# A change to a kernel

A Trainium2 kernel in Tile for eight cores. Each change is traced through the code before it is run; then its result is given, and at the end why.

## The inputs

From the reference program:

~~~python
D_MODEL = 1024
BATCH = 1
SEQ = 1024
DEPTH = 1
HEAD_DIM = 64
A_GROUPS = 12
A_WIDTH = A_GROUPS * HEAD_DIM
A_CHUNK = 128
B_BLOCKS = 12
B_WIDTH = 768
B_BLOCK_DIM = B_WIDTH // B_BLOCKS
B_CONV = 4
RG_C = 8.0
C_HEADS = 12
C_WIDTH = C_HEADS * HEAD_DIM
C_CONFIGS = ((128, 1), (512, 4), (2048, 16))
ATT_BLOCK = 128
N_BUCKETS = 32
MAX_DISTANCE = 2048
N_BRANCH = 3
D_FF = 2816
FFN_CONV = 3
EPS = 1e-6
NEG_INF = -1e30
IN_COLS = 2 * A_WIDTH + 2 * B_WIDTH + 3 * C_WIDTH + N_BRANCH * D_MODEL
kernel_name = "hybrid_gated_parallel_mixers"
_first_inputs = setup_float32
~~~

The reference program's inputs, by name, type and shape, before any split over the cores:

~~~text
x: bfloat16 [1, 1024, 1024]
c: bfloat16 [1, 1024]
w_ada: bfloat16 [1, 1024, 6144]
b_ada: bfloat16 [1, 6144]
norm1: bfloat16 [1, 1024]
w_in: bfloat16 [1, 1024, 8448]
a_ln: bfloat16 [1, 768]
a_ws: bfloat16 [1, 12, 128, 128]
a_bs: bfloat16 [1, 12, 128]
b_conv_w: bfloat16 [1, 4, 768]
b_conv_b: bfloat16 [1, 768]
b_wa: bfloat16 [1, 12, 64, 64]
b_ba: bfloat16 [1, 768]
b_wx: bfloat16 [1, 12, 64, 64]
b_bx: bfloat16 [1, 768]
b_lam: bfloat16 [1, 768]
rel_table: bfloat16 [32, 12]
p_a: bfloat16 [1, 768, 1024]
p_b: bfloat16 [1, 768, 1024]
p_c: bfloat16 [1, 768, 1024]
w_out: bfloat16 [1, 1024, 1024]
norm2: bfloat16 [1, 1024]
f_wgate: bfloat16 [1, 1024, 2816]
f_wup: bfloat16 [1, 1024, 2816]
f_conv_w: bfloat16 [1, 3, 2816]
f_conv_b: bfloat16 [1, 2816]
f_wdown: bfloat16 [1, 2816, 1024]
final_norm: bfloat16 [1024]
~~~

## The kernel

This version passes the check below. Parts that the changes do not touch are left out, as marked.

~~~python
import math
import numpy as np
import ml_dtypes
import concourse.bass as bass
from concourse import mybir
BF = mybir.dt.bfloat16
F32 = mybir.dt.float32
AF = mybir.ActivationFunctionType
OP = mybir.AluOpType
C8 = ("core_a", "core_b", "hbm")
GROUPS = [list(range(8))]
EPS = 1e-6
U_LEN = 1152
def input_shard_spec():
    return {
        "x": (None, C8, None),
        "f_wgate": (None, None, C8),
        "f_wup": (None, None, C8),
        "f_conv_w": (None, None, C8),
        "f_conv_b": (None, C8),
    }
def _bucket(dist):
    max_exact = 16
    d = np.maximum(dist, 1).astype(np.float32)
    large = max_exact + (np.log(d / max_exact) / np.log(2048 / max_exact) * 16).astype(np.int32)
    large = np.minimum(large, 31)
    return np.where(dist < max_exact, dist, large).astype(np.int32)
# ... lines 28 to 42 left out
    ident = np.eye(128, dtype=np.float32)
# ... lines 44 to 51 left out
def kernel(tc, ins, outs):
# ... lines 53 to 56 left out
    u_d = nc.dram_tensor("u_scratch", [2, U_LEN], F32)
    x = ins["x"]
    out = outs[0]
    w_in = ins["w_in"][0].rearrange("(k p) n -> p k n", p=128)
    w_ada = ins["w_ada"][0].rearrange("(p j) n -> p j n", j=8)
    g = nc.gpsimd
    sy = nc.sync
    def after(dma, on):
        tc.add_manual_dep(dma.ins, on.ins.name, mybir.DependencyInfo(mybir.DependencyClass.Sync, mybir.DependencyReason.DATA), reason="hold back")
        return dma
    def bcast(dst, src, name, **pat):
        with tc.collective(replica_groups=GROUPS, shared_outs=[dst], sems=1, stream=name) as cc:
            (recv,) = cc.sems
            n = cc.remote_dma_broadcast_einops(dst, src, remote_sem=recv, **pat)
            cc.wait_inc(recv, n, acquire=[dst])
            return cc.last_trigger
    def a2a(dst, src, name):
        pat = "R p S f -> S p R f" if len(dst.shape) == 3 else "R p S b f -> S p R b f"
        return bcast(dst, src, name, rearrange=pat)
    def ag(dst, src, name):
        pat = "R p f -> S p R f" if len(dst.shape) == 3 else "R p b f -> S p R b f"
        return bcast(dst, src, name, repeat=pat)
    with tc.sbuf_pool(name="pers", bufs=1) as pers, \
# ... lines 80 to 83 left out
        def mm_tile(shape=(128, 512), dt=F32):
            return psm.tile(list(shape), dt, name="mm", tag="mm")
        def big_tile(shape, dt=F32):
            return pss.tile(list(shape), dt, name="sps", tag="s")
        tcount = [0]
        def t_tile(shape, dt=F32, i=None):
            if i is None:
                tcount[0] += 1
                i = tcount[0] % 2
            return pst.tile(list(shape), dt, name="tps", tag=f"t{i}")
        xo = pers.tile([128, 1024], BF, name="xo")
        sy.dma_start(xo[:], x[0, :, :])
        con = pers.tile([128, 512], BF, name="con")
        sy.dma_start(con[:], main_d[:, :])
        cT = pers.tile([128, 8], BF, name="cT")
        nc.scalar.dma_start(cT[:], ins["c"][:, :].rearrange("o (p j) -> p (o j)", j=8))
        ident, tri, ones, flip = (con[:, i * 128:(i + 1) * 128] for i in range(4))
        vra = pers.tile([32, 128], BF, name="vra")
        vr = pers.tile([32, 128], BF, name="vr")
        nc.vector.memset(vra[:], 0.0)
        nc.vector.memset(vr[:], 0.0)
        nc.scalar.dma_start(vra[0:8, :], ins["norm1"][0].rearrange("(k p) -> k p", p=128))
        pidS = nc.sync.partition_id()
        hpS = pidS % 6
        bs = pers.tile([12, 128], BF, name="bs")
        vr2 = pers.tile([4, 384], BF, name="vr2")
        nc.vector.memset(vr2[:], 0.0)
        ind = pers.tile([12, 768], BF, name="ind")
# ... lines 112 to 115 left out
        mhalf = pers.tile([128, 8], F32, name="mhalf")
        nc.vector.memset(mhalf[:], -0.5)
        epsc = pers.tile([128, 1], F32, name="epsc")
        nc.vector.memset(epsc[:], EPS)
        vca = pers.tile([128, 32], F32, name="vca")
        vc = pers.tile([128, 32], F32, name="vc")
        vf = pers.tile([128, 3, 4], F32, name="vf")
        adaL = pers.tile([128, 6], F32, name="adaL")
        ada1 = pers.tile([128, 8, 2], F32, name="ada1")
        ada2 = pers.tile([128, 8, 4], F32, name="ada2")
# ... lines 126 to 128 left out
        s1 = pers.tile([128, 8], F32, name="s1")
        s2 = pers.tile([128, 8], F32, name="s2")
        g1h = pers.tile([128, 8], F32, name="g1h")
        sp4 = pers.tile([128, 2], F32, name="sp4")
        hb = pers.tile([128, 2], F32, name="hb")
        xTo = pers.tile([128, 8, 128], F32, name="xTo")
        wsT = pers.tile([128, 12, 128], BF, name="wsT")
        BB = pers.tile([128, 2, 1024], F32, name="BB", tag="BB")
        relx = pers.tile([36, 2], BF, name="relx")
        wab = pers.tile([128, 2, 128], BF, name="wab")
        aln = pers.tile([128, 768], BF, name="aln")
        qz = pers.tile([128, 2, 1024], BF, name="qz", tag="QZ")
        wpf = pers.tile([128, 3 * 6 * 1024], BF, name="wpf")
        wp = wpf[:].rearrange("p (b k n) -> p b k n", b=3, k=6)
        wo = pers.tile([128, 8, 1024], BF, name="wo", tag="WO")
        wg = pers.tile([128, 8, 352], BF, name="wg")
        wu = pers.tile([128, 8, 352], BF, name="wu")
        bdst = pers.tile([128, 8, 128], BF, name="bdst")
        cdst = pers.tile([128, 8, 128], BF, name="cdst")
        tr = pers.tile([128, 2, 1024], F32, name="tr", tag="TM")
        vln = pers.tile([128, 768], BF, name="vln")
        oa = pers.tile([128, 768], BF, name="oa")
        oT = pers.tile([128, 2, 6, 128], BF, name="oT")
        st6 = pers.tile([128, 2, 6], F32, name="st6")
        mv = pers.tile([128, 2], F32, name="mv")
        ra = pers.tile([128, 1], F32, name="ra")
        x0 = pers.tile([128, 1], F32, name="x0")
        nc.vector.memset(relx[:], 1.0)
        nc.vector.memset(wab[:], 0.0)
        nc.vector.memset(qz[64:128, 0, :], 0.0)
        nc.vector.memset(qz[0:64, 1, :], 0.0)
        with tc.sbuf_pool(name="ph1", bufs=1) as ph1:
            xnT = ph1.tile([128, 8, 1024], BF, name="xnT")
            wB = [ph1.tile([128, 8, 128], BF, name=f"wB{j}", tag=f"wB{j}") for j in range(4)]
            wT = ph1.tile([128, 8, 320], BF, name="wT")
            wG = ph1.tile([128, 8, 384], BF, name="wG")
            wsn = ph1.tile([128, 12, 128], BF, name="wsn")
            cond = ph1.tile([128, 8], BF, name="cond")
            with tc.sbuf_pool(name="ph0", bufs=1) as ph0:
                wada = ph0.tile([128, 8, 256], BF, name="wada")
                sy.dma_start(wada[:], w_ada[:, :, bass.ds(pidS * 256, 256)])
                xA = [ph0.tile([128, 8, 4, 128], BF, name=f"xA{i}") for i in range(2)]
                def load_b(j):
                    return sy.dma_start(wB[j][:], w_in[:, :, bass.ds(hpS * 128 + 1536 + 768 * j, 128)])
                sy.dma_start(vra[8:10, :], ins["b_ada"][:, bass.ds(pidS * 256, 256)].rearrange("o (s c) -> (o s) c", c=128))
                load_b(0)
                sy.dma_start(vr[22:26, :], ins["b_conv_w"][0, :, bass.ds(hpS * 128, 128)])
                for i, nm in enumerate(("b_conv_b", "b_ba", "b_bx", "b_lam")):
                    sy.dma_start(vr[26 + i:27 + i, :], ins[nm][:, bass.ds(hpS * 128, 128)])
                sy.dma_start(vr[18:22, :], ins["b_ada"][:, bass.ds(pidS * 512 + 2048, 512)].rearrange("o (s c) -> (o s) c", c=128))
                sy.dma_start(relx[0:32, :], ins["rel_table"][:, bass.ds(hpS * 2, 2)])
                for w, nm in enumerate(("b_wa", "b_wx")):
                    for j in range(2):
                        sy.dma_start(wab[64 * j:64 * j + 64, w, 64 * j:64 * j + 64],
                                     ins[nm][0, bass.ds(hpS * 2 + j, 1), :, :].rearrange("o i j -> i (o j)"))
                nc.scalar.preload_act_table_set("natural_log_exp_and_others")
                junk = ph0.tile([128, 1024], BF, name="junk")
                ssq = ph0.tile([128, 4], F32, name="ssq")
# ... lines 187 to 191 left out
                th = ph0.tile([128, 8], F32, name="th")
                nc.vector.tensor_scalar(th[:], cT[:], -80.0, None, op0=OP.max)
                nc.scalar.activation(th[:], th[:], AF.Exp, scale=-1.0)
                xs = ph0.tile([128, 1024], BF, name="xs")
# ... lines 196 to 199 left out
                xT = ph0.tile([128, 8, 128], BF, name="xT")
# ... lines 201 to 225 left out
                nc.vector.scalar_tensor_tensor(s1[:], SC1, 1.0, vca[:, 0:8], op0=OP.add, op1=OP.mult)
                last = trig[1]
                side = pers.tile([36, U_LEN], BF, name="side", tag="AD")
                after(load_b(2), trig[0])
                after(sy.dma_start(side[:], side_d[:, 0:U_LEN]), last)
                after(load_b(3), last)
                after(load_b(1), last)
                for i, col in enumerate((pidS * 96, pidS * 96 + 768)):
                    after(sy.dma_start(wT[:, :, 96 * i:96 * i + 96], w_in[:, :, bass.ds(col, 96)]), last)
                after(sy.dma_start(wT[:, :, 192:320], w_in[:, :, bass.ds(hpS * 128 + 4608, 128)]), last)
                def wpart(b, hf):
                    nm = ("p_a", "p_b", "p_c")[b]
                    return lambda: sy.dma_start(wp[:, b, 3 * hf:3 * hf + 3], ins[nm][0].rearrange("(k p) n -> p k n", p=128)[:, 3 * hf:3 * hf + 3])
                def wopart(hf):
                    return lambda: sy.dma_start(wo[:, 4 * hf:4 * hf + 4], ins["w_out"][0].rearrange("(k p) n -> p k n", p=128)[:, 4 * hf:4 * hf + 4])
                wada2 = []
                def load_ada2():
                    for j in range(4):
                        wada2.append(ph1.tile([128, 2, 512], BF, name=f"wadb{j}", tag=f"wB{j}"))
                        d = sy.dma_start(wada2[j][:], w_ada[:, 2 * j:2 * j + 2, bass.ds(pidS * 512 + 2048, 512)])
                    return d
                after(sy.dma_start(wG[:], w_in[:, :, bass.ds(pidS * 384 + 5376, 384)]), last)
                after(sy.dma_start(wsn[:], ins["a_ws"][0].rearrange("g t s -> t g s")), last)
                after(sy.dma_start(bs[:], ins["a_bs"][0]), last)
                after(sy.dma_start(ind[:], side_d[0:12, U_LEN:]), last)
                loads = [
                    lambda: sy.dma_start(aln[:], ins["a_ln"][0:1, :].broadcast_to([128, 768])),
                ] + [wpart(0, 0), wpart(0, 1), load_ada2] + [wpart(b, hf) for b in (1, 2) for hf in range(2)] + [wopart(0), wopart(1)] + [
                    lambda: sy.dma_start(wg[:], ins["f_wgate"][0].rearrange("(k p) n -> p k n", p=128)),
                    lambda: sy.dma_start(wu[:], ins["f_wup"][0].rearrange("(k p) n -> p k n", p=128)),
                ]
                def more(inst, n=1):
                    for _ in range(n):
                        if loads:
                            after(loads.pop(0)(), inst)
                def modulate(k):
                    src = xA[k // 4][:, :, k % 4, :]
                    dst = xnT[:, k, :].rearrange("p (r t) -> p r t", t=128)
                    if k % 4 == 2:
                        nc.scalar.activation(dst, src, AF.Identity, bias=SH1[:, k:k + 1], scale=s1[:, k:k + 1])
                    else:
                        nc.vector.tensor_scalar(dst, src, s1[:, k:k + 1], SH1[:, k:k + 1], op0=OP.mult, op1=OP.add)
                us = pers.tile([2, U_LEN], F32, name="us", tag="GD")
                mx = ph1
                def proj(w, n):
                    ps = mm_tile()
                    for k in range(8):
                        nc.tensor.matmul(ps[:], lhsT=w[:, k, :], rhs=xnT[:, k, n * 512:(n + 1) * 512], start=k == 0, stop=k == 7)
                    return ps
                xp = mx.tile([128, 3 + 1024], BF, name="xp")
# ... lines 276 to 292 left out
                lm = ph0.tile([128, 4], F32, name="lm")
                nc.vector.tensor_scalar(lm[:, 0:1], vc[:, 29:30], -1.0, 0.0, op0=OP.mult, op1=OP.max)
                nc.vector.scalar_tensor_tensor(lm[:, 1:2], lm[:, 0:1], 2.0, vc[:, 29:30], op0=OP.mult, op1=OP.add)
                nc.scalar.activation(lm[:, 2:3], lm[:, 1:2], AF.Exp, scale=-1.0)
                nc.scalar.activation(lm[:, 3:4], lm[:, 2:3], AF.Ln, bias=1.0)
                nc.vector.tensor_tensor(lm[:, 0:1], lm[:, 0:1], lm[:, 3:4], op=OP.add)
                nc.vector.tensor_scalar(sp4[:, 0:1], lm[:, 0:1], 4.0, None, op0=OP.mult)
                nc.vector.tensor_scalar(sp4[:, 1:2], lm[:, 0:1], -4.0, None, op0=OP.mult)
                nc.vector.tensor_scalar(hb[:], vc[:, 27:29], 0.5, None, op0=OP.mult)
                nc.scalar.preload_act_table_set("exp_and_others")
            with tc.sbuf_pool(name="mix", bufs=1, reuse_waits="tile") as mx:
                xb = mx.tile([128, 1024], BF, name="xb")
                c1 = mx.tile([128, 1024], F32, name="c1")
                av = mx.tile([128, 1024], F32, name="av")
                c2, xi = tr[:, 0, :], tr[:, 1, :]
                kT = mx.tile([128, 1024], BF, name="kT")
                gb = mx.tile([128, 1024], BF, name="gb")
                asrc = mx.tile([128, 8, 192], BF, name="asrc")
                vv = mx.tile([128, 8, 2, 65], BF, name="vv")
                bsrc = mx.tile([128, 8, 128], BF, name="bsrc")
                csrc = mx.tile([128, 8, 128], BF, name="csrc")
                gsrc = mx.tile([128, 8, 3, 128], BF, name="gsrc")
                nc.vector.memset(vv[:, :, :, 64:65], 1.0)
                nc.vector.tensor_scalar(c1[:], xp[:, 3:1027], vc[:, 25:26], vc[:, 26:27], op0=OP.mult, op1=OP.add)
                nc.vector.scalar_tensor_tensor(c1[:], xp[:, 2:1026], vc[:, 24:25], c1[:], op0=OP.mult, op1=OP.add)
                nc.vector.scalar_tensor_tensor(c1[:], xp[:, 1:1025], vc[:, 23:24], c1[:], op0=OP.mult, op1=OP.add)
                nc.vector.scalar_tensor_tensor(xb[:], xp[:, 0:1024], vc[:, 22:23], c1[:], op0=OP.mult, op1=OP.add)
                for n in range(2):
                    ps = proj(wB[2], n)
                    sl = slice(n * 512, (n + 1) * 512)
                    for h in range(2):
                        r_ = slice(64 * h, 64 * h + 64)
                        dst = qz[r_, h, sl].rearrange("p (b t) -> p b t", t=128)[:, :, ::-1]
                        src = ps[r_, :].rearrange("p (b t) -> p b t", t=128)
                        nc.scalar.activation(dst, src, AF.Copy, scale=-0.125)
                ps = proj(wB[3], 0)
                i_ = nc.scalar.activation(kT[:, 0:512], ps[:], AF.Copy)
                more(i_)
                def table(n):
                    ups = t_tile((2, 384))
                    nc.tensor.matmul(ups[:], lhsT=relx[:], rhs=side[:, n * 384:(n + 1) * 384], start=True, stop=True)
                    nc.vector.tensor_scalar(us[:, n * 384:(n + 1) * 384], ups[:], -1.0, None, op0=OP.mult)
# ... lines 335 to 339 left out
                for w in range(2):
                    ps = big_tile((128, 1024))
                    for n in range(2):
                        nc.tensor.matmul(ps[:, n * 512:(n + 1) * 512], lhsT=wab[:, w, :], rhs=xb[:, n * 512:(n + 1) * 512], start=True, stop=True)
                    nc.scalar.activation(tr[:, w, :], ps[:], AF.Tanh, bias=hb[:, w:w + 1], scale=0.5)
                table(2)
                nc.scalar.activation(av[:], tr[:, 0, :], AF.Exp, bias=sp4[:, 1:2], scale=sp4[:, 1:2])
                nc.scalar.activation(c2, tr[:, 0, :], AF.Tanh, bias=sp4[:, 0:1], scale=sp4[:, 0:1])
                nc.scalar.preload_act_table_set("sqrt_and_others")
                nc.vector.scalar_tensor_tensor(xi, tr[:, 1, :], 1.0, xb[:], op0=OP.add, op1=OP.mult)
                nc.vector.tensor_tensor(c1[:], av[:], av[:], op=OP.mult)
                nc.vector.scalar_tensor_tensor(c1[:], c1[:], 1.0, c2, op0=OP.add, op1=OP.mult)
                g.dma_start(u_d[:, :], us[:])
                for h in range(2):
                    g.dma_start(BB[:, h, :], bass.AP(u_d, h * U_LEN, [[1, 128], [1, 1024]]))
                def gate(b, n, chunk):
                    ps = mm_tile()
                    for k in range(8):
                        nc.tensor.matmul(ps[:], lhsT=wG[:, k, b * 128:(b + 1) * 128], rhs=xnT[:, k, n * 512:(n + 1) * 512], start=k == 0, stop=k == 7)
                        if chunk and k % 2 == 1 and k < 7:
                            yield .53
                    more(nc.scalar.activation(gsrc[:, 4 * n:4 * n + 4, b, :], ps[:].rearrange("p (s t) -> p s t", t=128), AF.Tanh, scale=0.5))
                    yield .53
                nc.scalar.activation(c1[:], c1[:], AF.Sqrt)
                nc.scalar.preload_act_table_set("gelu_apprx_tanh_and_others")
                adst = pers.tile([128, 8, 192], BF, name="adst", tag="AD")
                gdst = pers.tile([128, 8, 3, 128], BF, name="gdst", tag="GD")
                gflat = gdst[:].rearrange("p r j t -> p (r j) t")
                list(gate(0, 0, False))
                nc.vector.tensor_copy(x0[:], xi[:, 0:1])
                nc.vector.scalar_tensor_tensor(xi, c1[:], 0.5, xi, op0=OP.mult, op1=OP.mult)
                nc.vector.tensor_scalar(xi[:, 0:1], x0[:], 0.5, None, op0=OP.mult)
                nc.vector.tensor_tensor_scan(c1[:], av[:], xi, 0.0, op0=OP.mult, op1=OP.add)
                gps_ = big_tile((128, 1024))
                for n in range(2):
                    for k in range(8):
                        nc.tensor.matmul(gps_[:, n * 512:(n + 1) * 512], lhsT=wB[1][:, k, :], rhs=xnT[:, k, n * 512:(n + 1) * 512], start=k == 0, stop=k == 7)
                i_ = nc.scalar.activation(gb[:], gps_[:], AF.Gelu_apprx_tanh)
                more(i_, 2)
                nc.vector.tensor_tensor(bsrc[:].rearrange("p s t -> p (s t)"), c1[:], gb[:], op=OP.mult)
                a2a(bdst[:], bsrc[:], "B")
                SP_, PB, PT, ST, OPS = {}, {}, {}, {}, {}
                at = tc.sbuf_pool(name="att", bufs=2)
                with at as at:
                    def S(qb):
                        w = (qb + 1) * 128
                        for h in range(2):
                            sps = SP_[h] = big_tile((128, 1024))
                            for n in range(0, w, 512):
                                e = min(n + 512, w)
                                nc.tensor.matmul(sps[:, n:e], lhsT=qz[:, h, qb * 128:(qb + 1) * 128], rhs=kT[:, n:e], start=True, stop=True)
                    SBT = {}
                    def TT(qb, h):
                        w = (qb + 1) * 128
                        if h == 0:
                            ST[qb] = at.tile([128, 4], F32, name="st")
                        sb = SBT[h] = at.tile([128, 1024], F32, name="sb")
                        nc.vector.tensor_tensor_reduce(sb[:, 0:w], SP_[h][:, 0:w], BB[:, h, 896 - qb * 128:1024], 1.0, 3e38, OP.add, OP.min, ST[qb][:, h:h + 1])
                    def E(qb, h):
                        w = (qb + 1) * 128
                        pb = PB[h] = at.tile([128, 1024], BF, name=f"pb{h}", bufs=1)
                        return nc.scalar.activation(pb[:, 0:w], SBT[h][:, 0:w], AF.Exp, bias=ST[qb][:, h:h + 1], scale=-1.0)
                    def T(qb, h):
                        w = (qb + 1) * 128
                        tps = t_tile((128, 1024), BF, h)
                        for kb in range(qb + 1):
                            nc.tensor.transpose(tps[:, kb * 128:(kb + 1) * 128], PB[h][:, kb * 128:(kb + 1) * 128], ident)
                        pt = PT[h] = at.tile([128, 1024], BF, name=f"pt{h}", bufs=1)
                        if h == 0:
                            nc.scalar.activation(pt[:, 0:w], tps[:, 0:w], AF.Copy)
                        else:
                            nc.vector.tensor_copy(pt[:, 0:w], tps[:, 0:w])
                    def PV(qb):
                        ops = t_tile((128, 2, 65), F32, 0)
                        for h in range(2):
                            for kb in range(qb + 1):
                                nc.tensor.matmul(ops[:, h, :], lhsT=PT[h][:, kb * 128:(kb + 1) * 128], rhs=vv[:, kb, h, :], start=kb == 0, stop=kb == qb)
                        nc.vector.reciprocal(ST[qb][:, 2:4], ops[:, :, 64])
                        nc.vector.tensor_tensor(csrc[:, qb, :].rearrange("p (h e) -> p h e", h=2), ops[:, :, 0:64],
                                                ST[qb][:, 2:4].unsqueeze(2).broadcast_to([128, 2, 64]), op=OP.mult)
                    tm2 = []
                    sh2 = pers.tile([128, 8, 2], BF, name="sh2")
                    sh2f = pers.tile([128, 8], F32, name="sh2f")
                    bgu = pers.tile([128, 3, 2], F32, name="bgu")
                    gbias = pers.tile([128, 3], F32, name="gbias")
                    wsum = pers.tile([128, 3], F32, name="wsum")
                    fd = pers.tile([128, 8, 128], BF, name="fd")
                    def filler():
                        yield from gate(0, 1, True)
                        yield from gate(1, 0, True)
                        def ln():
                            for i in range(2):
                                nc.vector.bn_stats(st6[:, i, :], adst[:, 4 * i:4 * i + 4, 96:192])
                                if i == 1:
                                    nc.vector.bn_aggr(mv[:], st6[:].rearrange("p a b -> p (a b)"))
                                    nc.vector.tensor_scalar(ra[:], mv[:, 1:2], EPS, None, op0=OP.add)
                                    g.tensor_tensor(ra[:], ra[:], mhalf[:, 0:1], op=OP.pow)
                                yield
                            nc.vector.tensor_scalar(vln[:].rearrange("p (r c) -> p r c", c=96), adst[:, :, 96:192], mv[:, 0:1], ra[:], op0=OP.subtract, op1=OP.mult)
                            yield
                            nc.vector.tensor_tensor(vln[:], vln[:], aln[:], op=OP.mult)
                        steps = ln()
                        for b, n in ((1, 1), (2, 0), (2, 1)):
                            for i, cost in enumerate(gate(b, n, True)):
                                if i == 1 or (i == 3 and b == 2):
                                    next(steps, None)
                                yield cost
                        a2a(gdst[:], gsrc[:], "G")
                        for q in range(2):
                            ps = mm_tile((128, 768), BF)
                            for i in range(6):
                                nc.tensor.transpose(ps[:, i * 128:(i + 1) * 128], wsn[:, q * 6 + i, :], ident)
                            nc.vector.tensor_tensor(wsT[:, q * 6:q * 6 + 6, :], ps[:].rearrange("p (g t) -> p g t", t=128),
                                                    tri.unsqueeze(1).broadcast_to([128, 6, 128]), op=OP.mult)
                            yield .4
                        aps2 = mm_tile((128, 8))
                        for s in range(4):
                            for j in range(8):
# ... lines 458 to 461 left out
                        for i in range(2):
                            ps = mm_tile((128, 384))
                            nc.tensor.matmul(ps[:], lhsT=bs[:], rhs=ind[:, i * 384:(i + 1) * 384], start=True, stop=False)
                            for gg in range(6):
                                gi = i * 6 + gg
                                nc.tensor.matmul(ps[:, gg * 64:(gg + 1) * 64], lhsT=wsT[:, gi, :], rhs=vln[:, gi * 64:(gi + 1) * 64], start=False, stop=gg == 5)
                            nc.vector.tensor_tensor(oa[:, i * 384:(i + 1) * 384].rearrange("p (r c) -> p r c", c=96), ps[:].rearrange("p (r c) -> p r c", c=96), adst[:, 4 * i:4 * i + 4, 0:96], op=OP.mult)
                            yield .5
                        mgt = pers.tile([128, 2, 8, 128], F32, name="mgt", tag="TM")
                        tm2.append(mgt)
                        for b in (1, 0):
                            src = oT[:, 0] if b == 0 else bdst[:]
                            for c in range(4):
                                sl = slice(2 * c, 2 * c + 2)
                                ps = mm_tile((128, 2, 128))
                                for m in range(2):
                                    for k in range(6):
                                        nc.tensor.matmul(ps[:, m, :], lhsT=wp[:, b, k, (2 * c + m) * 128:(2 * c + m + 1) * 128], rhs=src[:, k, :], start=k == 0, stop=k == 5)
                                nc.vector.scalar_tensor_tensor(mgt[:, b, sl, :], gflat[:, 8 * b + 2 * c:8 * b + 2 * c + 2, :], 1.0, ps[:], op0=OP.add, op1=OP.mult)
                                if b == 0:
                                    g.tensor_tensor(mgt[:, 0, sl, :], mgt[:, 0, sl, :], mgt[:, 1, sl, :], op=OP.add)
                                yield .8
                                if b == 0 and c == 2:
                                    nc.vector.tensor_copy(sh2[:, :, 0], SH2)
                                    nc.vector.tensor_tensor(sh2f[:], SH2, sh2[:, :, 0], op=OP.subtract)
                                    nc.vector.tensor_copy(sh2[:, :, 1], sh2f[:])
                                    nc.vector.tensor_scalar(g1h[:], G1, 0.5, None, op0=OP.mult)
                                    nc.vector.scalar_tensor_tensor(s2[:], SC2, 1.0, vc[:, 8:16], op0=OP.add, op1=OP.mult)
                                    nc.vector.tensor_tensor(wsum[:], vf[:, :, 0], vf[:, :, 1], op=OP.add)
                                    nc.vector.tensor_tensor(wsum[:], wsum[:], vf[:, :, 2], op=OP.add)
                                    g.tensor_tensor(fd[:], ident.unsqueeze(1).broadcast_to([128, 8, 128]), vc[:, 0:8].unsqueeze(2).broadcast_to([128, 8, 128]), op=OP.mult)
                                if b == 1 and c == 1:
                                    to_channels(0, lambda j: oa[:, j * 128:(j + 1) * 128], ident)
                                    yield .4
                    def to_channels(i, src, perm):
                        ps = mm_tile((128, 768), BF)
                        for j in range(6):
                            nc.tensor.transpose(ps[:, j * 128:(j + 1) * 128], src(j), perm)
                        dst = oT[:, i].rearrange("p k t -> p (k t)")
                        if i == 0:
                            nc.scalar.activation(dst, ps[:], AF.Copy)
                        else:
                            nc.vector.tensor_copy(dst[:, 0:384], ps[:, 0:384])
                            nc.scalar.activation(dst[:, 384:768], ps[:, 384:768], AF.Copy)
                        return oT[:, i]
                    fl = filler()
                    def fill(us):
                        while us > 0:
                            c = next(fl, None)
                            if c is None:
                                return
                            us -= c
                    order = [7, 6, 5, 4, 0, 3, 1, 2]
                    for t in range(8):
                        if t == 6:
                            S(7)
                            TT(7, 0)
                            TT(7, 1)
                        ps = (t_tile if t in (1, 2) else mm_tile)((128, 320))
                        for k in range(8):
                            nc.tensor.matmul(ps[:], lhsT=xnT[:, k, t * 128:(t + 1) * 128], rhs=wT[:, k, :], start=k == 0, stop=k == 7)
                        i_ = nc.scalar.activation(asrc[:, t, :], ps[:, 0:192], AF.Gelu_apprx_tanh)
                        nc.scalar.activation(vv[:, t, :, 0:64], ps[:, 192:320].rearrange("p (h e) -> p h e", h=2), AF.Copy)
                        if t in (0, 3, 6):
                            more(i_)
                    nc.scalar.preload_act_table_set("exp_and_others")
                    a2a(adst[:], asrc[:], "A")
                    fill(1.0)
                    E(7, 0)
                    E(7, 1)
                    quota = [1.8, 1.6, 1.6, 1.4, 1.3, 1.2, 1.1, 1.0]
                    for i, qb in enumerate(order):
                        nx = order[i + 1] if i < 7 else None
                        if nx is not None:
                            S(nx)
                            TT(nx, 0)
                            TT(nx, 1)
                        fill(quota[i] * .5)
                        T(qb, 0)
                        T(qb, 1)
                        if nx is not None:
                            E(nx, 0)
                        fill(quota[i] * .25)
                        if nx is not None:
                            E(nx, 1)
                        fill(quota[i] * .25)
                        PV(qb)
                    a2a(cdst[:], csrc[:], "C")
                    fill(99)
                    mgt = tm2[0]
                    while loads:
                        more(last)
        with tc.sbuf_pool(name="ph2", bufs=1, reuse_waits="tile") as p2:
            mg = mgt[:, 0]
            tm = mgt[:, 1]
            mgb = p2.tile([128, 8, 128], BF, name="mgb")
            bps = big_tile((128, 3, 2, 2))
            nc.vector.memset(bps[:], 0.0)
            def shift_part(ts):
                for t in ts:
                    pw = (128, 128, 96)[t]
                    for wi, wt in enumerate((wg, wu)):
                        for k in range(8):
                            nc.tensor.matmul(bps[0:pw, t, wi, :], lhsT=wt[:, k, t * 128:t * 128 + pw], rhs=sh2[:, k, :], start=k == 0, stop=k == 7)
            src = to_channels(1, lambda j: cdst[:, j, :], flip)
            shift_part((0,))
            def ctile(c):
                return (mm_tile if c % 2 == 0 else t_tile)((128, 2, 128))
            for c in range(4):
                ps = ctile(c)
                sl = slice(2 * c, 2 * c + 2)
                for m in range(2):
                    for k in range(6):
                        nc.tensor.matmul(ps[:, m, :], lhsT=wp[:, 2, k, (2 * c + m) * 128:(2 * c + m + 1) * 128], rhs=src[:, k, :], start=k == 0, stop=k == 5)
                nc.vector.scalar_tensor_tensor(tm[:, sl, :], gflat[:, 16 + 2 * c:18 + 2 * c, :], 1.0, ps[:], op0=OP.add, op1=OP.mult)
                nc.vector.tensor_tensor(mgb[:, sl, :], mg[:, sl, :], tm[:, sl, :], op=OP.add)
            x1T = pers.tile([128, 8, 128], F32, name="x1T", tag="BB")
            xn2 = wpf[:, 0:8192].rearrange("p (c r f) -> p c r f", c=4, r=8)
            r2b = p2.tile([128, 8, 128], F32, name="r2b")
            sq = p2.tile([128, 8, 128], BF, name="sq")
            ys = p2.tile([128, 8, 128], BF, name="ys")
            nc.scalar.preload_act_table_set("natural_log_exp_and_others")
            def wout(ps, c, m, ks):
                mm = 2 * c + m
                for k in ks:
                    nc.tensor.matmul(ps[:, m, :], lhsT=wo[:, k, mm * 128:(mm + 1) * 128], rhs=mgb[:, k, :], start=m == 0 and k == 0, stop=m == 1 and k == 7)
# ... lines 588 to 612 left out
            r2 = p2.tile([128, 128], F32, name="r2")
# ... lines 614 to 621 left out
            wd = p2.tile([128, 3, 8, 1024], BF, name="wd")
# ... lines 623 to 626 left out
            with tc.sbuf_pool(name="ffn", bufs=2) as fp:
                PW = (128, 128, 96)
                units = [(t, n) for t in range(3) for n in range(2)]
                hdst, hsrc, gps = [], [], []
                for t in range(3):
                    hsrc.append(p2.tile([128, 8, 128], BF, name=f"hs{t}"))
                    hdst.append(p2.tile([128, 8, 128], BF, name=f"hd{t}"))
                    gps.append(fp.tile([128, 2 + 1024], BF, name=f"gp{t}", bufs=1))
                nc.gpsimd.memset(hsrc[2][96:128], 0.0)
                PS = []
# ... lines 637 to 639 left out
                def banks(i):
                    fn = (mm_tile, lambda: big_tile((128, 512)), lambda: t_tile((128, 512)))[i % 3]
                    if PS[i] is None:
                        PS[i] = [fn(), fn()]
                    return PS[i]
                def mms(i, wi, ks):
                    t, n = units[i]
                    pw = PW[t]
                    wt = (wg, wu)[wi]
                    for k in ks:
                        nc.tensor.matmul(banks(i)[wi][0:pw, :], lhsT=wt[:, k, t * 128:t * 128 + pw], rhs=xn2[:, k // 2, 4 * n:4 * n + 4, (k % 2) * 128:(k % 2) * 128 + 128], start=k == 0, stop=k == 7)
                def pview(i, wi):
                    return banks(i)[wi][0:PW[units[i][0]], :].rearrange("p (s t) -> p s t", t=128)
                CV, GE, UP = {}, {}, {}
                def head(i):
                    t, n = units[i]
                    pw, gp = PW[t], gps[t]
                    nc.vector.tensor_tensor(gp[0:pw, 2 + n * 512:2 + (n + 1) * 512].rearrange("p (s t) -> p s t", t=128), pview(i, 0), r2b[0:pw, 4 * n:4 * n + 4, :], op=OP.mult)
                    cv = CV[i] = fp.tile([128, 512], F32, name="cv")
                    nc.scalar.activation(cv[0:pw, :], gp[0:pw, 2 + n * 512:514 + n * 512], AF.Copy, scale=vf[0:pw, t, 2:3])
                def conv(i):
                    t, n = units[i]
                    pw, gp, cv = PW[t], gps[t], CV[i]
                    nc.vector.scalar_tensor_tensor(cv[0:pw, :], gp[0:pw, 1 + n * 512:513 + n * 512], vf[0:pw, t, 1:2], cv[0:pw, :], op0=OP.mult, op1=OP.add)
                    nc.vector.scalar_tensor_tensor(cv[0:pw, :], gp[0:pw, n * 512:512 + n * 512], vf[0:pw, t, 0:1], cv[0:pw, :], op0=OP.mult, op1=OP.add)
                    ge = GE[i] = fp.tile([128, 512], BF, name="ge")
                    nc.scalar.activation(ge[0:pw, :], cv[0:pw, :], AF.Gelu_apprx_tanh, bias=gbias[0:pw, t:t + 1])
                    up = UP[i] = fp.tile([128, 512], F32, name="up")
                    nc.vector.tensor_tensor(up[0:pw, :].rearrange("p (s t) -> p s t", t=128), pview(i, 1), r2b[0:pw, 4 * n:4 * n + 4, :], op=OP.mult)
                def tail(i):
                    t, n = units[i]
                    pw = PW[t]
                    if i == 5:
                        nc.vector.scalar_tensor_tensor(hsrc[t][0:pw, 4 * n:4 * n + 4, :].rearrange("p s t -> p (s t)"), UP[i][0:pw, :], bgu[0:pw, t, 1:2], GE[i][0:pw, :], op0=OP.add, op1=OP.mult)
                    else:
                        up = UP[i]
                        nc.scalar.activation(up[0:pw, :], up[0:pw, :], AF.Identity, bias=bgu[0:pw, t, 1:2])
                        g.tensor_tensor(hsrc[t][0:pw, 4 * n:4 * n + 4, :].rearrange("p s t -> p (s t)"), up[0:pw, :], GE[i][0:pw, :], op=OP.mult)
                    if n == 1:
                        a2a(hdst[t][:], hsrc[t][:], f"H{t}")
# ... lines 680 to 701 left out
                fin = [pers.tile([64, 2, 8, 512], BF, name="fin0", tag="WO")[:], wpf[0:64, 8192:16384].rearrange("p (h r f) -> p h r f", h=2, r=8)]
                X2, SQ, SPS, OPS2, YP = {}, {}, {}, {}, {}
                def down(q, ms, ts):
                    tk = slice(64 * q, 64 * q + 64)
                    for m in ms:
                        for t in ts:
                            for r in range(8):
                                nc.tensor.matmul(YP[q][m // 6 if q else m // 4][:, m % 6 if q else m % 4, :], lhsT=wd[0:PW[t], t, r, m * 128:(m + 1) * 128], rhs=hdst[t][0:PW[t], r, tk],
                                                 start=t == 0 and r == 0 and (q == 1 or m % 4 == 0), stop=t == 2 and r == 7 and (q == 1 or m % 4 == 3))
                def post(q, ms):
                    tk = slice(64 * q, 64 * q + 64)
                    for m in ms:
                        nc.vector.scalar_tensor_tensor(X2[q][:, m, :], YP[q][m // 6 if q else m // 4][:, m % 6 if q else m % 4, :], G2[:, m:m + 1], x1T[:, m, tk], op0=OP.mult, op1=OP.add)
                    nc.scalar.activation(SQ[q][:, ms[0]:ms[-1] + 1, :], X2[q][:, ms[0]:ms[-1] + 1, :], AF.Square)
                def turn(q, ms):
                    for m in ms:
                        nc.tensor.matmul(OPS2[q][m // 4][:, (m % 4) * 128:(m % 4 + 1) * 128], lhsT=X2[q][:, m, :], rhs=fd[:, m, :], start=True, stop=True)
                    for m in ms:
                        nc.tensor.matmul(SPS[q][:], lhsT=SQ[q][:, m, :], rhs=ones[:, 0:1], start=m == 0, stop=m == 7)
                def finish(q):
                    op_ = OPS2[q]
                    sf = p2.tile([64, 1], F32, name=f"sf{q}")
# ... lines 724 to 733 left out
                for q in range(2):
                    X2[q] = fp.tile([128, 8, 64], BF, name="x2", tag="ge")
                    SQ[q] = fp.tile([128, 8, 64], BF, name="sq2", tag="up")
# ... lines 737 to 756 left out
~~~

## The check

Each version is built for the chip and then run in the instruction-level simulator with its race detector on. The run must end, and the outputs must be finite and agree with the reference within bounds. A version can fail by a data race, a semaphore race, a deadlock, NaN or inf, wrong values, a read of memory that it has not written, or a refusal by the build. The simulator fills memory that was never written with NaN and refuses most reads of bytes that still belong to an earlier tile. Tile gives a tile its slot at its first write; tiles of one tag take their slots in the order in which the code first writes them, while other ready work may be reordered; a deadlock over slots is found when the kernel is built. The race detector takes semaphore waits and drains, with what follows from them, as order. Queue order serves between TensorE's matmuls and transposes, except in the row-tile case below; on another engine it does not order a compute instruction's write after an earlier compute instruction's read, whatever the distance. It also counts as data races, when nothing orders them, two engines on one PSUM bank and 32-partition quadrant, reads included; two matmuls from different row tiles of one tiling mode into one bank and quadrant; and two Pool instructions in which different Q7 cores both read or both write the same 16 partitions, the cores being counted from each operand's start partition. A wait on an engine's compute instruction covers its earlier compute instructions. Most reads of SBUF or PSUM bytes last written under another tensor's name are refused, padding included.

## Change 1, to the kernel above

~~~diff
--- before.py
+++ after.py
@@ -105,6 +105,9 @@
         nc.scalar.dma_start(vra[0:8, :], ins["norm1"][0].rearrange("(k p) -> k p", p=128))
         pidS = nc.sync.partition_id()
         hpS = pidS % 6
+        spare, last_core = pidS // 6, pidS // 7
+        def head_col(base, slot):
+            return (hpS * 128 + base + spare * (7424 + 128 * slot - base) + last_core * 384) % 8321
         bs = pers.tile([12, 128], BF, name="bs")
         vr2 = pers.tile([4, 384], BF, name="vr2")
         nc.vector.memset(vr2[:], 0.0)
@@ -161,7 +164,7 @@
             xnT = ph1.tile([128, 8, 1024], BF, name="xnT")
             wB = [ph1.tile([128, 8, 128], BF, name=f"wB{j}", tag=f"wB{j}") for j in range(4)]
             wT = ph1.tile([128, 8, 320], BF, name="wT")
-            wG = ph1.tile([128, 8, 384], BF, name="wG")
+            wG = ph1.tile([128, 8, 256], BF, name="wG")
             wsn = ph1.tile([128, 12, 128], BF, name="wsn")
             cond = ph1.tile([128, 8], BF, name="cond")
             with tc.sbuf_pool(name="ph0", bufs=1) as ph0:
@@ -169,7 +172,8 @@
                 sy.dma_start(wada[:], w_ada[:, :, bass.ds(pidS * 256, 256)])
                 xA = [ph0.tile([128, 8, 4, 128], BF, name=f"xA{i}") for i in range(2)]
                 def load_b(j):
-                    return sy.dma_start(wB[j][:], w_in[:, :, bass.ds(hpS * 128 + 1536 + 768 * j, 128)])
+                    base = 1536 + 768 * j
+                    return sy.dma_start(wB[j][:], w_in[:, :, bass.ds(hpS * 128 + base if j == 1 else head_col(base, {2: 0, 3: 1, 0: 2}[j]), 128)])
                 sy.dma_start(vra[8:10, :], ins["b_ada"][:, bass.ds(pidS * 256, 256)].rearrange("o (s c) -> (o s) c", c=128))
                 load_b(0)
                 sy.dma_start(vr[22:26, :], ins["b_conv_w"][0, :, bass.ds(hpS * 128, 128)])
@@ -232,7 +236,7 @@
                 after(load_b(1), last)
                 for i, col in enumerate((pidS * 96, pidS * 96 + 768)):
                     after(sy.dma_start(wT[:, :, 96 * i:96 * i + 96], w_in[:, :, bass.ds(col, 96)]), last)
-                after(sy.dma_start(wT[:, :, 192:320], w_in[:, :, bass.ds(hpS * 128 + 4608, 128)]), last)
+                after(sy.dma_start(wT[:, :, 192:320], w_in[:, :, bass.ds(head_col(4608, 3), 128)]), last)
                 def wpart(b, hf):
                     nm = ("p_a", "p_b", "p_c")[b]
                     return lambda: sy.dma_start(wp[:, b, 3 * hf:3 * hf + 3], ins[nm][0].rearrange("(k p) n -> p k n", p=128)[:, 3 * hf:3 * hf + 3])
@@ -244,7 +248,7 @@
                         wada2.append(ph1.tile([128, 2, 512], BF, name=f"wadb{j}", tag=f"wB{j}"))
                         d = sy.dma_start(wada2[j][:], w_ada[:, 2 * j:2 * j + 2, bass.ds(pidS * 512 + 2048, 512)])
                     return d
-                after(sy.dma_start(wG[:], w_in[:, :, bass.ds(pidS * 384 + 5376, 384)]), last)
+                after(sy.dma_start(wG[:], w_in[:, :, bass.ds(pidS * 256 + 5376, 256)]), last)
                 after(sy.dma_start(wsn[:], ins["a_ws"][0].rearrange("g t s -> t g s")), last)
                 after(sy.dma_start(bs[:], ins["a_bs"][0]), last)
                 after(sy.dma_start(ind[:], side_d[0:12, U_LEN:]), last)
@@ -301,9 +305,9 @@
                 nc.vector.tensor_scalar(hb[:], vc[:, 27:29], 0.5, None, op0=OP.mult)
                 nc.scalar.preload_act_table_set("exp_and_others")
             with tc.sbuf_pool(name="mix", bufs=1, reuse_waits="tile") as mx:
-                xb = mx.tile([128, 1024], BF, name="xb")
-                c1 = mx.tile([128, 1024], F32, name="c1")
-                av = mx.tile([128, 1024], F32, name="av")
+                xb = mx.tile([128, 1040], BF, name="xb", tag="xb")[:, 0:1024]
+                c1 = mx.tile([128, 1024], F32, name="c1", tag="c1")
+                av = mx.tile([128, 1024], F32, name="av", tag="av")
                 c2, xi = tr[:, 0, :], tr[:, 1, :]
                 kT = mx.tile([128, 1024], BF, name="kT")
                 gb = mx.tile([128, 1024], BF, name="gb")
@@ -311,12 +315,12 @@
                 vv = mx.tile([128, 8, 2, 65], BF, name="vv")
                 bsrc = mx.tile([128, 8, 128], BF, name="bsrc")
                 csrc = mx.tile([128, 8, 128], BF, name="csrc")
-                gsrc = mx.tile([128, 8, 3, 128], BF, name="gsrc")
+                gsrc = mx.tile([128, 8, 2, 128], BF, name="gsrc")
                 nc.vector.memset(vv[:, :, :, 64:65], 1.0)
                 nc.vector.tensor_scalar(c1[:], xp[:, 3:1027], vc[:, 25:26], vc[:, 26:27], op0=OP.mult, op1=OP.add)
                 nc.vector.scalar_tensor_tensor(c1[:], xp[:, 2:1026], vc[:, 24:25], c1[:], op0=OP.mult, op1=OP.add)
                 nc.vector.scalar_tensor_tensor(c1[:], xp[:, 1:1025], vc[:, 23:24], c1[:], op0=OP.mult, op1=OP.add)
-                nc.vector.scalar_tensor_tensor(xb[:], xp[:, 0:1024], vc[:, 22:23], c1[:], op0=OP.mult, op1=OP.add)
+                nc.vector.scalar_tensor_tensor(xb, xp[:, 0:1024], vc[:, 22:23], c1[:], op0=OP.mult, op1=OP.add)
                 for n in range(2):
                     ps = proj(wB[2], n)
                     sl = slice(n * 512, (n + 1) * 512)
@@ -346,7 +350,7 @@
                 nc.scalar.activation(av[:], tr[:, 0, :], AF.Exp, bias=sp4[:, 1:2], scale=sp4[:, 1:2])
                 nc.scalar.activation(c2, tr[:, 0, :], AF.Tanh, bias=sp4[:, 0:1], scale=sp4[:, 0:1])
                 nc.scalar.preload_act_table_set("sqrt_and_others")
-                nc.vector.scalar_tensor_tensor(xi, tr[:, 1, :], 1.0, xb[:], op0=OP.add, op1=OP.mult)
+                nc.vector.scalar_tensor_tensor(xi, tr[:, 1, :], 1.0, xb, op0=OP.add, op1=OP.mult)
                 nc.vector.tensor_tensor(c1[:], av[:], av[:], op=OP.mult)
                 nc.vector.scalar_tensor_tensor(c1[:], c1[:], 1.0, c2, op0=OP.add, op1=OP.mult)
                 g.dma_start(u_d[:, :], us[:])
@@ -363,7 +367,7 @@
                 nc.scalar.activation(c1[:], c1[:], AF.Sqrt)
                 nc.scalar.preload_act_table_set("gelu_apprx_tanh_and_others")
                 adst = pers.tile([128, 8, 192], BF, name="adst", tag="AD")
-                gdst = pers.tile([128, 8, 3, 128], BF, name="gdst", tag="GD")
+                gdst = pers.tile([128, 8, 2, 128], BF, name="gdst", tag="GD")
                 gflat = gdst[:].rearrange("p r j t -> p (r j) t")
                 list(gate(0, 0, False))
                 nc.vector.tensor_copy(x0[:], xi[:, 0:1])
@@ -378,6 +382,15 @@
                 more(i_, 2)
                 nc.vector.tensor_tensor(bsrc[:].rearrange("p s t -> p (s t)"), c1[:], gb[:], op=OP.mult)
                 a2a(bdst[:], bsrc[:], "B")
+                rqk = mx.tile([128, 2, 8, 128], BF, name="rqk", tag="av")
+                rx = mx.tile([128, 8, 128], BF, name="rx", tag="c1")
+                rv = mx.tile([128, 8, 130], BF, name="rv", tag="xb")
+                blocks = lambda a: a.rearrange("p (s t) -> p s t", t=128)
+                a2a(rqk[:, 1], blocks(kT[:]), "RK")
+                a2a(rx[:], blocks(xp[:, 3:1027]), "RX")
+                for h in range(2):
+                    r_ = slice(64 * h, 64 * h + 64)
+                    a2a(rqk[r_, 0], blocks(qz[r_, h, :]), f"RQ{h}")
                 SP_, PB, PT, ST, OPS = {}, {}, {}, {}, {}
                 at = tc.sbuf_pool(name="att", bufs=2)
                 with at as at:
@@ -439,11 +452,12 @@
                             yield
                             nc.vector.tensor_tensor(vln[:], vln[:], aln[:], op=OP.mult)
                         steps = ln()
-                        for b, n in ((1, 1), (2, 0), (2, 1)):
+                        for b, n in ((1, 1),):
                             for i, cost in enumerate(gate(b, n, True)):
-                                if i == 1 or (i == 3 and b == 2):
-                                    next(steps, None)
+                                next(steps, None)
                                 yield cost
+                        for _ in steps:
+                            pass
                         a2a(gdst[:], gsrc[:], "G")
                         for q in range(2):
                             ps = mm_tile((128, 768), BF)
@@ -468,7 +482,6 @@
                             nc.vector.tensor_tensor(oa[:, i * 384:(i + 1) * 384].rearrange("p (r c) -> p r c", c=96), ps[:].rearrange("p (r c) -> p r c", c=96), adst[:, 4 * i:4 * i + 4, 0:96], op=OP.mult)
                             yield .5
                         mgt = pers.tile([128, 2, 8, 128], F32, name="mgt", tag="TM")
-                        tm2.append(mgt)
                         for b in (1, 0):
                             src = oT[:, 0] if b == 0 else bdst[:]
                             for c in range(4):
@@ -490,6 +503,16 @@
                                     nc.vector.tensor_tensor(wsum[:], vf[:, :, 0], vf[:, :, 1], op=OP.add)
                                     nc.vector.tensor_tensor(wsum[:], wsum[:], vf[:, :, 2], op=OP.add)
                                     g.tensor_tensor(fd[:], ident.unsqueeze(1).broadcast_to([128, 8, 128]), vc[:, 0:8].unsqueeze(2).broadcast_to([128, 8, 128]), op=OP.mult)
+                                if b == 1 and c == 0:
+                                    gC = pers.tile([128, 8, 128], BF, name="gC", tag="AD")
+                                    tm2.extend((gC, mgt))
+                                    gv = gC[:].rearrange("p (r s) t -> p r s t", r=2)
+                                    ps = mm_tile((128, 2, 128), BF)
+                                    for r in range(2):
+                                        nc.tensor.transpose(ps[:, r, :], rv[:, 6 + r, :].rearrange("p (h e) -> p h e", h=2)[:, :, 0:64], ident)
+                                    for slot, (src_, sc) in enumerate(((rqk[:, 0, 6:8, ::-1], -4.0), (rqk[:, 1, 6:8, :], 0.5), (rx[:, 6:8, :], 0.5), (ps[:], 0.5))):
+                                        nc.scalar.activation(gv[:, :, slot, :], src_, AF.Tanh, scale=sc)
+                                    yield .3
                                 if b == 1 and c == 1:
                                     to_channels(0, lambda j: oa[:, j * 128:(j + 1) * 128], ident)
                                     yield .4
@@ -526,10 +549,11 @@
                             more(i_)
                     nc.scalar.preload_act_table_set("exp_and_others")
                     a2a(adst[:], asrc[:], "A")
+                    a2a(rv[:], vv[:].rearrange("p s h e -> p s (h e)"), "RV")
                     fill(1.0)
                     E(7, 0)
                     E(7, 1)
-                    quota = [1.8, 1.6, 1.6, 1.4, 1.3, 1.2, 1.1, 1.0]
+                    quota = [1.4, 1.2, 1.2, 1.0, 0.9, 0.8, 0.8, 0.8]
                     for i, qb in enumerate(order):
                         nx = order[i + 1] if i < 7 else None
                         if nx is not None:
@@ -547,16 +571,16 @@
                         fill(quota[i] * .25)
                         PV(qb)
                     a2a(cdst[:], csrc[:], "C")
+                    bps = big_tile((128, 3, 2, 2))
+                    nc.vector.memset(bps[:], 0.0)
                     fill(99)
-                    mgt = tm2[0]
+                    gC, mgt = tm2
                     while loads:
                         more(last)
         with tc.sbuf_pool(name="ph2", bufs=1, reuse_waits="tile") as p2:
             mg = mgt[:, 0]
             tm = mgt[:, 1]
             mgb = p2.tile([128, 8, 128], BF, name="mgb")
-            bps = big_tile((128, 3, 2, 2))
-            nc.vector.memset(bps[:], 0.0)
             def shift_part(ts):
                 for t in ts:
                     pw = (128, 128, 96)[t]
@@ -573,7 +597,7 @@
                 for m in range(2):
                     for k in range(6):
                         nc.tensor.matmul(ps[:, m, :], lhsT=wp[:, 2, k, (2 * c + m) * 128:(2 * c + m + 1) * 128], rhs=src[:, k, :], start=k == 0, stop=k == 5)
-                nc.vector.scalar_tensor_tensor(tm[:, sl, :], gflat[:, 16 + 2 * c:18 + 2 * c, :], 1.0, ps[:], op0=OP.add, op1=OP.mult)
+                nc.vector.scalar_tensor_tensor(tm[:, sl, :], gC[:, 2 * c:2 * c + 2, :], 1.0, ps[:], op0=OP.add, op1=OP.mult)
                 nc.vector.tensor_tensor(mgb[:, sl, :], mg[:, sl, :], tm[:, sl, :], op=OP.add)
             x1T = pers.tile([128, 8, 128], F32, name="x1T", tag="BB")
             xn2 = wpf[:, 0:8192].rearrange("p (c r f) -> p c r f", c=4, r=8)
~~~

### Trace

1. Hunks in order.
- `head_col(base, slot)`: new column expression from `spare`, `last_core` and `hpS`.
- `wG` goes from 384 to 256 columns.
- `load_b` uses `head_col` for j = 2, 3, 0 with slots 0, 1, 2. The `wT` V columns use slot 3.
- The `wG` load starts at `pidS * 256 + 5376`.
- `xb`, `c1`, `av` get explicit tags. `xb` becomes a 1024-column view of a 1040-column tile.
- `gsrc` and `gdst` have two blocks per core instead of three.
- New tiles `rqk` (tag av), `rx` (tag c1), `rv` (tag xb). New exchanges RK, RX, RQ0, RQ1, RV.
- The filler runs one gate under `ln` instead of three, then drains `steps`.
- New `gC` (tag AD), two transposes, four Tanh.
- `quota` is lowered. `bps` and its memset move before `fill(99)`. The merge reads `gC`.

2. Do the columns cover branch C's gates? IN_COLS = 1536 + 1536 + 2304 + 3072 = 8448. The gates start at 5376, and branch C's at 5376 + 2048 = 7424.
- Cores 0–5: `spare` = 0, so the column is `hpS * 128 + base`, at most 640 + 4608 = 5248, as before.
- Core 6: `hpS` = 0, and base cancels, giving 7424 + 128·slot: 7424, 7552, 7680, 7808.
- Core 7: `hpS` = 1, giving 128 + 7424 + 128·slot + 384 = 7936 + 128·slot, the last being 8320.
- The `% 8321` changes none of these. It caps the start at 8320, and 8320 + 128 = 8448 is in bounds.
- The multipliers 7424 + 128·slot − base are 4352, 3712, 6144 and 3200, all positive.

The eight blocks are covered once.

3. Branches A and B: core r loads columns 5376 + 256r, hence blocks 2r and 2r+1. `gdst` is `[p, r, j, t]`, flattened to 2r + j, and the merge reads `gflat[:, 8 * b + 2 * c:...]` for b = 0, 1, that is blocks 0–15. `gate(b, ...)` is called with b in {0, 1} only, so `wG` up to 256 is not exceeded. All four slices of `gsrc` are written by gates (0,0), (0,1), (1,0), (1,1) before `a2a(gdst[:], gsrc[:], "G")`.

4. Does each slot carry what `gC` expects? `gv` is `[p, r, slot, t]`, index 4r + slot.
- Slot 0 is Q: `qz` holds −0.125·q reversed in each block. Read with `::-1` and scale −4.0, this gives 0.5·q in natural order.
- Slot 1 is `kT`, scale 0.5. Slot 2 is X from `wB[0]`, via `xp[:, 3:1027]`. The lines that fill `xp` are left out, but the convolution reads these columns as the current token.
- Slot 3 is V, token-major in `vv`, so it needs the transpose.

The other gates use `AF.Tanh, scale=0.5`, so the forms agree; the bf16 step is a small extra rounding. The merge's other operand is `src` after `flip`, so its tokens are natural too.

5. Exchange shapes. Pattern `R p S f -> S p R f` sends token block S to core S and lands at index R. `blocks(kT[:])` is [128, 8, 128], `rqk[:, 1]` the same. `qz[r_, h, :]` is [64, 8, 128] on partitions 0–63 or 64–127, and `rqk[r_, 0]` is on the same partitions. Only the written half of `qz` per head is sent. `vv` flattened is [128, 8, 130], as is `rv`. The ones columns were set by the memset, so all 130 are written. Each byte read later (`6:8`) was received under its new name.

6. Slots reused with bufs=1. Bytes: `av` 4096 and `rqk` 2·8·128·2 = 4096; `c1` 4096 and `rx` 2048; `xb` 2080 and `rv` 8·130·2 = 2080. Is any old tile read later? `av` is last read by the scan, `c1` by the `bsrc` product, `xb` by the `xi` product and the `wab` matmuls. All are in the code before `a2a(rqk[:, 1]...)`. A peer's write into this core needs this core's release; `shared_outs=[dst]` ties the destination to the collective, whose ready signals peers wait for. RQ0 and RQ1 write other parts of `rqk` after RK has taken the slot. How the collective builder orders the second ready signal behind the old tile's release is not printed, which leaves some risk.

7. Sources: `kT`, `qz`, `xp`, `vv` are not rewritten after the sends in the printed lines. Later pools that reuse their space wait on tracked readers, as with `asrc` and `csrc`.

8. Tag AD: `side`, `adst`, `gC`. `gC` is first written at b = 1, c = 0. The last `adst` readers are the two `oa` products, traced earlier in the same generator, and `ln` is drained before G. No cycle: those products do not need `gC`. Size 2048 against 3072.

9. `ln` steps: `gate(1, 1, True)` yields at k = 1, 3, 5 and at the end, four times. `next` does stats 0, then stats 1 with `ra`, then `vln`, then the `aln` product. The generator is finished, and `for _ in steps` adds nothing.

10. Loads: with two fewer gates, do any arrive after a read in program order? Printed calls of `more`: kT 1, gate(0,0) 2, `gb` 4, t = 0, 3, 6 → 7, then gates (0,1), (1,0), (1,1) → 10. The list of 12 is aln, p_a twice, ada2, p_b twice, p_c twice, wo twice, wg, wu. `aln` is pop 1 before `ln`; `load_ada2` pop 4 before `aps2`; p_b's second half pop 6. By the printed calls, only `wg` and `wu` are left for `while loads: more(last)`, and `shift_part` reads them after that. An additional call in the left-out lines would only move loads earlier.

11. The transposes: `rv[:, 6 + r, :]` is viewed as [128, 2, 64] with step 65 between heads, giving 128 columns. Output `ps[:, r, :]` is 128 bf16 at byte 256r, within one bank, with unit step and even length, so every pair is an aligned word, as the Trainium skill's PSUM page asks. Does the builder take a two-level free pattern as the transposed operand? The operand steps partitions in dim 0 only, and later dims are element steps along the partition, which the skill's SBUF page allows. A shape check in the builder is not visible. The Tanh reads bf16 PSUM on ScalarE, where any dtype may be read. GpSimd does not touch it.

12. Activation tables: Tanh is in `exp_and_others`, the set active here, per the skill's ScalarE page.

13. `bps`: the first write follows the last `S(nx)` in tag s. The filler's printed tiles are `mm_tile`, so nothing in it waits for the slot that `bps` holds. Lines 458–461 are left out but follow `aps2 = mm_tile(...)`. The memset is followed by the same matmuls as before.

14. Do spare cores produce NaN? They run attention and recurrence on gate projections. The exponent uses the row minimum of the negated scores, so each row sum is at least about 1. The argument of Sqrt is (a² + 1)·tanh of a nonnegative number. Their `bdst` and `cdst` blocks 6 and 7 are not read, since k and j stop at 5.

15. Space falls: `wG` −2048, `gsrc` −2048, GD to 4608, `xb` +32.

16. No fault was found in the printed lines. The riskiest new access is the remote write into `rqk` over `av`, closed by the scan preceding it in the code and by `shared_outs=[dst]`. The second risk is the two-level transpose operand. The forecast is a pass.

Verdict before the run: it passes the check (chance of passing: 73 in 100).

### Result

The version was refused by the build.

~~~text
AssertionError: matmul: the stationary operand (lhsT) lowers to [[1040, 128], [65, 2], [1, 64]], which must be a [K, M] pattern with exactly one free dimension (got 3 dims including the partition dim); slice or rearrange lhsT so its free dims merge (the compiler back end: "RHS AP can only have one free dimension")
~~~

## Trying a fix

The message says that the stationary operand of a TensorE instruction must have one free dimension. In [[1040, 128], [65, 2], [1, 64]], 1040 is `rv`'s row of 8 blocks of 130 elements over 128 partitions; 65 is the step between two heads; 64 is what `[:, :, 0:64]` keeps. The dropped ones column leaves a gap, so 65 and 64 cannot merge. The transposes that the change added for `gC` pass this view as their input, which is the stationary operand. Step 11 asked about it but argued only from partition addressing. The repair must give each transpose 128 adjacent columns: a copy packs blocks 6 and 7 into [128, 2, 128]. This leaves the RV exchange and its 130-column blocks unchanged. The other printed transposes already take contiguous columns.

~~~diff
--- before.py
+++ after.py
@@ -508,7 +508,10 @@
                                     tm2.extend((gC, mgt))
                                     gv = gC[:].rearrange("p (r s) t -> p r s t", r=2)
+                                    rvc = pers.tile([128, 2, 128], BF, name="rvc")
+                                    for r in range(2):
+                                        nc.vector.tensor_copy(rvc[:, r, :].rearrange("p (h e) -> p h e", h=2), rv[:, 6 + r, :].rearrange("p (h e) -> p h e", h=2)[:, :, 0:64])
                                     ps = mm_tile((128, 2, 128), BF)
                                     for r in range(2):
-                                        nc.tensor.transpose(ps[:, r, :], rv[:, 6 + r, :].rearrange("p (h e) -> p h e", h=2)[:, :, 0:64], ident)
+                                        nc.tensor.transpose(ps[:, r, :], rvc[:, r, :], ident)
                                     for slot, (src_, sc) in enumerate(((rqk[:, 0, 6:8, ::-1], -4.0), (rqk[:, 1, 6:8, :], 0.5), (rx[:, 6:8, :], 0.5), (ps[:], 0.5))):
                                         nc.scalar.activation(gv[:, :, slot, :], src_, AF.Tanh, scale=sc)
~~~

Each transpose now reads one contiguous run of 128 columns, in the same head order, so the refusal should go. `rvc` adds 512 bytes per partition to `pers`, while tag GD there falls from 6144 to 4608, so space should hold. The copies wait for RV and have their own tile, so no slot cycle appears. The refusal stopped the trace of the code before scheduling and simulation, so a fault in the reuse of `av`, `c1` and `xb` by exchanges may still show. Chance of passing: 72 in 100.

The patched version passed the check.

The run confirms that packing V into `rvc` satisfies the stationary-operand rule and the check finds no second fault, including in the reuse of `av`, `c1` and `xb`; nothing was run on a chip. The repair asked for 128 adjacent columns, which is more than the message demands: it asks only that the free dims merge into one. The patch removes the refused operand. It keeps the whole change and costs two VectorE copies and 512 bytes per partition. Another place to mend is the layout of `vv`, with both heads' values adjacent, where `rhs=vv[:, kb, h, :]` must still take each head's ones column with its values.

## Why change 1 failed

The deciding rule comes from the message, which quotes the compiler back end: a stationary operand is one partition dim and one free dim. Being legal element steps along a partition is not enough. Before the change, the ones columns in `vv` did no harm, because TensorE read `vv` only as the moving operand `rhs=vv[:, kb, h, :]`, one head at a time.

On a chip. The build refuses this version, so no program exists and nothing reaches a chip.

The trace in hindsight. Step 11 reached the place and went wrong in closing it. It asked "Does the builder take a two-level free pattern as the transposed operand?" and answered from the rule that later dims are element steps along the partition. That rule governs which partitions an operand touches; the number of free dims of a stationary operand is a separate limit. The step then left the builder's shape check as not visible, and step 16 ranked the operand only second. Its statement that no fault was found in the printed lines was wrong in effect: the refused operand is printed in the change.

The printed code gave a warning: the other stationary operands and transpose inputs whose slices are printed, such as `wsn[:, q * 6 + i, :]`, `cdst[:, j, :]` and `PB[h][:, kb * 128:(kb + 1) * 128]`, have one contiguous free dim.

Step 10's count of the printed calls holds: with `load_ada2` the list has 12 entries, and the 10 printed pops by themselves would leave `wg` and `wu`. Step 9's count of four yields also holds. The risk that step 6 left open, the remote write into `rqk` over `av`, did not show as a fault when the patched version passed.

To carry over. When a change adds a TensorE transpose or matmul, write out the step and count pairs of the stationary operand and check that its free dims merge into one; a slice that skips a padding column between heads does not.
